# A change to a kernel

A Trainium2 kernel in raw Bass. Each change is traced through the code before it is run; then its result is given, and at the end why.

## The inputs

From the reference program:

~~~python
D_MODEL = 1024
BATCH = 1
SEQ = 512
DEPTH = 2
DEC_BATCH = 8
DEC_SEQ = 4
PAST_LEN = 512
PAGE_SIZE = 128
N_MIXERS = 2
N_ATTN_LAYERS = (DEPTH + 1) // 2
N_REC_LAYERS = DEPTH // 2
N_HEADS = 16
HEAD_DIM = D_MODEL // N_HEADS
KV_GROUPS = 2
HEADS_PER_GROUP = N_HEADS // KV_GROUPS
CMP_BLOCK = 32
CMP_STRIDE = 16
CMP_HIDDEN = 256
SEL_BLOCK = 64
SEL_TOPK = 16
WINDOW = 512
Q_BLOCK = 64
NSA_Q_COLS = N_HEADS * HEAD_DIM
NSA_KV_COLS = 6 * KV_GROUPS * HEAD_DIM
NSA_IN_COLS = NSA_Q_COLS + NSA_KV_COLS + 3 * N_HEADS
ATTN_SCALE = HEAD_DIM ** -0.5
FORCE_SCORE = 1e6
NEG_INF = -1e30
D_RNN = D_MODEL
RG_BLOCKS = 4
RG_BLOCK_DIM = D_RNN // RG_BLOCKS
RG_CONV = 4
RG_C = 8.0
D_FF = 3 * D_MODEL
FFN_CONV = 3
D_PLE = 256
ALPHA = (2 * DEPTH) ** 0.25
BETA = (8 * DEPTH) ** -0.25
LN_EPS = 1e-5
kernel_name = 'nsa_rglru_convffn_hybrid_step'
~~~

The reference program's inputs, by name, type and shape:

~~~text
x_prompt: float32 [1, 512, 1024]
x_sample: float32 [8, 4, 1024]
cache_nsa_kv: float32 [1, 40, 128, 4, 2, 64]
cache_nsa_win: float32 [1, 8, 512, 2, 2, 64]
state_rglru_h: float32 [1, 8, 1024]
state_rglru_conv: float32 [1, 8, 3, 1024]
state_ffn_conv: float32 [2, 8, 2, 6144]
page_table: int32 [8, 4]
p_prompt: float32 [2, 1, 512, 256]
p_sample: float32 [2, 8, 4, 256]
nsa_w_in: float32 [1, 1024, 1840]
nsa_w_out: float32 [1, 1024, 1024]
nsa_cmp_pe: float32 [1, 2, 32, 64]
nsa_cmp_w1: float32 [1, 2, 32, 64, 256]
nsa_cmp_b1: float32 [1, 2, 256]
nsa_cmp_w2: float32 [1, 2, 256, 64]
rg_w_in: float32 [1, 1024, 2048]
rg_conv_w: float32 [1, 4, 1024]
rg_conv_b: float32 [1, 1024]
rg_gate_a_w: float32 [1, 4, 256, 256]
rg_gate_a_b: float32 [1, 1024]
rg_gate_x_w: float32 [1, 4, 256, 256]
rg_gate_x_b: float32 [1, 1024]
rg_lambda: float32 [1, 1024]
rg_w_out: float32 [1, 1024, 1024]
ffn_w_up: float32 [2, 1024, 6144]
ffn_conv_w: float32 [2, 3, 6144]
ffn_conv_b: float32 [2, 6144]
ffn_w_down: float32 [2, 3072, 1024]
ln_mix_g: float32 [2, 1024]
ln_mix_b: float32 [2, 1024]
ln_ffn_g: float32 [2, 1024]
ln_ffn_b: float32 [2, 1024]
ple_w_proj: float32 [2, 256, 1024]
ple_w_gate: float32 [2, 1024, 1024]
~~~

## The kernel

This version passes the check below. Parts that the changes do not touch are left out, as marked.

~~~python
from contextlib import ExitStack
import numpy as np
import concourse.bass as bass
from concourse import mybir
F32 = mybir.dt.float32
F32R = mybir.dt.float32r
BF16 = mybir.dt.bfloat16
I32 = mybir.dt.int32
ALU = mybir.AluOpType
ACT = mybir.ActivationFunctionType
AX_X = mybir.AxisListType.X
P = 128
D = 1024
KT = D // P
SEQ = 512
NB, NS = 8, 4
HALF = 272
HP = 256
TOK = 2 * HALF
HD = 64
NJ = 8
# ... lines 22 to 29 left out
CH = KT * P
OPW = 4624
IN_TILES = ["kcmp", "vcmp", "ksel", "vsel", "kwin", "vwin", "gate"] + ["q"] * 8
def plan():
# ... lines 34 to 50 left out
    section("w_out", 8, lambda n: "dve", one)
# ... lines 52 to 61 left out
C0, O0, TAKER, LAST_USER, USED_UP = plan()
N_CHUNKS = len(LAST_USER)
RAWS, SLOTS, AHEAD = 2, 4, 3
# ... lines 65 to 79 left out
def build(nc, a, outs):
    ctx = ExitStack()
    with ctx:
        def sb(name, cols, dt=F32, parts=P):
            return ctx.enter_context(nc.sbuf_tensor(name, [parts, cols], dt))
# ... lines 85 to 90 stand in the diff
        X_AT = nc.sbuf_base
        X = sb("X", KT * TOK)
        PAR = sb("PAR", NPAR)
# ... lines 94 to 97 left out
        SMALL = sb("SMALL", 512)
# ... lines 99 to 101 left out
        ARENA_AT = nc.sbuf_base
        ARENA = sb("ARENA", NA)
        def over(name, base, col, cols):
            return nc.alloc_sbuf_tensor_at(name, [P, cols], F32R, offset=base + 4 * col)[:, :]
        PS = ctx.enter_context(nc.psum_tensor("PS", [P, 8, 512], F32))
        def carve(at, sizes):
            views = []
            for n in sizes:
                views.append(ARENA[:, at:at + n])
                at += n
            assert at <= NA, (at, NA)
            return views, at
        sizes = [8192, 1024, 192, 256, 256, 192, 16, 128, 2048, 1024, 1024, 1024]
        (CACHE, VM, KS, QS, KC, GT, GS, _, KT4, KR, XPR, VH_), at = carve(0, sizes)
        (W2, AT, HS, HPR, GTC), _ = carve(at, [256, 578, 1024, 128, TOK])
        at_kcz, at_kt4 = sum(sizes[:7]), sum(sizes[:8])
        KH, KL = over("KH", ARENA_AT, at_kt4 + 2048, 1024), over("KL", ARENA_AT, at_kt4 + 3072, 1024)
        VH, VL = over("VH", ARENA_AT, at_kt4 + 4096, 1024), over("VL", ARENA_AT, at_kt4 + 1024, 1024)
        SC, ZERO = KT4[:, 0:512], SMALL[:, 499:500]
        VCZ = over("VCZ", ARENA_AT, at_kt4 + 512, 512)
        KCZ = over("KCZ", ARENA_AT, at_kcz, 128)
        (PB,), _ = carve(at, [2048])
        QF = X[:, 0:NJ * SEQ].rearrange("p (j t) -> p j t", j=NJ)
# ... lines 125 to 131 stand in the diff
        SQ4 = (SQ[:, 0:TOK], SQ[:, TOK:2 * TOK], G1[:, 0:TOK], PR)
        XSUM_ = LT[:, TOK:2 * TOK]
        RES = SMALL[:, 500:501]
# ... lines 135 to 138 left out
        XH3, XL3 = t3(XH[:, 0:KT * TOK]), t3(XL[:, 0:KT * TOK])
# ... lines 140 to 149 left out
        raw_landed = [sem(f"raw_landed{i}") for i in range(RAWS)]
        hi_ready, lo_ready = sem("hi_ready"), sem("lo_ready")
        tile_done = sem("tile_done")
        act_took, dve_took = sem("act_took"), sem("dve_took")
        act_chain, dve_chain, pool_chain = sem("act_chain"), sem("dve_chain"), sem("pool_chain")
        phase_end = sem("phase_end")
        x_back = sem("x_back")
        x_landed, par_landed, page_landed = sem("x_landed"), sem("par_landed"), sem("page_landed")
        cmp_landed, cache_landed = sem("cmp_landed"), [sem("cache_landed0"), sem("cache_landed1")]
        w2_landed, st_landed, p_landed = sem("w2_landed"), sem("st_landed"), sem("p_landed")
        consts_ready = sem("consts_ready")
        xh_ready, xl_ready = sem("xh_ready"), sem("xl_ready")
        gh_ready, gl_ready = sem("gh_ready"), sem("gl_ready")
        shift_landed = sem("shift_landed")
        cs_hi, cs_lo = sem("cs_hi"), sem("cs_lo")
        kv_out, qk_hi, qk_lo, vcz_clear = sem("kv_out"), sem("qk_hi"), sem("qk_lo"), sem("vcz_clear")
        pc_scaled, pc_hi, pc_lo = sem("pc_scaled"), sem("pc_hi"), sem("pc_lo")
        ps_ready = sem("ps_ready")
        win_landed = sem("win_landed")
        hid_sum, hid_ready, w2_done, w2_took = sem("hid_sum"), sem("hid_ready"), sem("w2_done"), sem("w2_took")
        tr_done, tr_took = sem("tr_done"), sem("tr_took")
# ... lines 171 to 176 stand in the diff
        r0_ready, n_ready, ln_out, scale_set = sem("r0_ready"), sem("n_ready"), sem("ln_out"), sem("scale_set")
        v_ready, xsum_ready, pair_ready = sem("v_ready"), sem("xsum_ready"), sem("pair_ready")
        ext_free, old_in, tap0_done, gelu_done = (sem("ext_free"), sem("old_in"),
                                                                      sem("tap0_done"), sem("gelu_done"))
        prod_done = sem("prod_done")
        ph_ready, pl_ready = sem("ph_ready"), sem("pl_ready")
        y_ready = sem("y_ready")
        rec_ready, m_ready, lam_ready, sp_ready = sem("rec_ready"), sem("m_ready"), sem("lam_ready"), sem("sp_ready")
        sig_ready, a_ready, sqrt_ready, h_ready = (sem("sig_ready"), sem("a_ready"), sem("sqrt_ready"),
                                                          sem("h_ready"))
        XL_COUNT = {name: 8 * n for n, name in enumerate(("x", "ln1_0", "x1", "ln1_1"))}
        GL_COUNT = {"ffn0": 1, "ln2_0": 25, "rec": 33, "gated": 41, "ffn1": 49, "ln2_1": 73}
        XSUM = (1, 4, 5, 8)
# ... lines 190 to 202 stand in the diff
            def did(self, ins):
                self.n += 1
                ins.then_inc(self.s, 1)
            def sync(self):
                self.eng.wait_ge(self.s, self.n)
        def wait_taken(eng, o, t=None):
            who, n = taken(o)
            if t is None:
                eng.wait_ge(act_took if who == "act" else dve_took, n)
            elif who == "act":
                eng.wait_ge(act_took, 16 * t + n)
            else:
                eng.wait_ge(dve_took, 8 * t + n)
# ... lines 216 to 219 left out
        def at_phase(eng, n):
            eng.wait_ge(phase_end, 3 * n)
            if n == 1:
                eng.wait_ge(tr_done, 2)
            elif n == 2:
                eng.wait_ge(ot_done, 2)
            else:
                eng.wait_ge(tile_done, O0["rec"] if n == 3 else O0["ffn1"])
# ... lines 228 to 234 left out
        def split_lo(dve, c, t=None):
            s = c % SLOTS
            dve.wait_ge(hi_ready, dyn(c + 1, t, 24))
            nc.vector.tensor_tensor(LO[:, s * CH:(s + 1) * CH], RAW[:, (c % RAWS) * CH:(c % RAWS + 1) * CH],
# ... lines 239 to 247 stand in the diff
                    self.c += 1
        block = ctx.enter_context(nc.Block())
        @block.sync
        def _(sp):
# ... lines 252 to 257 left out
            with sp.Fori(1, N_CHUNKS // RAWS) as r:
# ... lines 259 to 262 left out
            for c in range(N_CHUNKS // RAWS * RAWS, N_CHUNKS):
# ... lines 264 to 266 left out
        def _(pool):
# ... lines 268 to 272 left out
            CR = CACHE.rearrange("p (n c) -> p n c", n=NB * PAGES)
# ... lines 274 to 299 left out
            for kv in range(2):
                pool.wait_ge(act_took, kv + 1)
                for gg in range(2):
                    for pr in range(2):
                        src = KR[gg * 64:gg * 64 + 64, kv * 512 + pr * 256:kv * 512 + pr * 256 + 256]
                        dst = XPR[pr * 64:pr * 64 + 64, kv * 512 + gg * 256:kv * 512 + gg * 256 + 256]
                        pool.dma_start(dst, src).then_inc(shift_landed, 16)
# ... lines 307 to 312 left out
            with nc.allow_non_contiguous_dma(reason="48 gates per sampled token, 4 bytes each"):
                for h in range(2):
                    for bs in range(4 * NS):
                        rows = gsc[h].rearrange("(b j s) r -> b s j r", b=4, j=NJ)[bs // NS, bs % NS]
                        pool.dma_start(rows, GTC[0:48, h * HALF + HP + bs:h * HALF + HP + bs + 1]).then_inc(gate_dma, 16)
# ... lines 318 to 320 left out
            CA = CACHE.rearrange("p (k b n c) -> p k b n c", k=2, b=4, n=PAGES)
            def load_cache(hb):
                for bb in range(4):
                    b = 4 * hb + bb
                    for n in range(PAGES):
                        pg = pool.value_load(PAGE[0:1, b * PAGES + n:b * PAGES + n + 1], min_val=0,
# ... lines 327 to 343 stand in the diff
                base_a = taken(O0[f"ffn{layer}"])[1] - 1
                at_phase(pool, ph)
                pool.dma_start(ST[:, :], a["ffn_state"][layer]).then_inc(st_landed, 16)
# ... lines 347 to 393 left out
        def _(act):
            s = nc.scalar
            chain = Chain(act, act_chain)
            splits = Splits(act, split_hi)
            act.wait_ge(x_landed, 16)
            for k in range(KT):
                s.activation(XH3[:, k, :], X3[:, k, :], ACT.Copy).then_inc(xh_ready, 1)
                if k in (0, 1, 2):
# ... lines 402 to 407 stand in the diff
                for b in range(NB):
                    ins = s.activation(out[:, b], CR[:, b * PAGES:(b + 1) * PAGES, kv], ACT.Copy)
                    if b < NB - 1:
                        chain.did(ins)
                ins.then_inc(cs_hi, 1)
            def cmp_hi_prompt(kv, dst):
                out = dst[:, 4096:OPW].rearrange("p (m c) -> p m c", m=8)
# ... lines 415 to 420 left out
            for n in range(15):
                act.wait_ge(tile_done, n + 1)
                o = banks(n)
                if n < 2:
                    for h in range(2):
                        dst = KR[:, n * 512:(n + 1) * 512].rearrange("p (r m h c) -> p h c m r", r=2, m=8, h=2)
                        chain.did(s.activation(dst[:, h], o[:, h, 0:HP].rearrange("p (c m r) -> p c m r", m=8, r=2),
                                               ACT.Copy))
                elif n < 6:
                    at = {2: 0, 3: 2, 4: 1, 5: 3}[n] * SEQ
                    chain.did(s.activation(KT4[:, at:at + SEQ].rearrange("p (h t) -> p h t", h=2),
# ... lines 432 to 434 left out
                else:
# ... lines 436 to 440 left out
                    qs = QS.rearrange("p (h b j s) -> p h b j s", h=2, b=4, j=NJ)
# ... lines 442 to 446 left out
                splits.after(n)
# ... lines 448 to 455 left out
            for n in range(8):
                kv, hh = n // 4, (n // 2) % 2
                o = O0["cmp"] + n
# ... lines 459 to 465 left out
                else:
                    act.wait_ge(hid_sum, n // 2 + 1)
                    bt = SMALL[:, 8 + n // 2:9 + n // 2]
                    hs = HS[:, hh * 512:(hh + 1) * 512].rearrange("p (r c) -> p r c", c=32)[:, :, 0:NC]
                    hp = HPR[:, hh * 64:(hh + 1) * 64].rearrange("p (r c) -> p r c", c=32)[:, :, 0:NC]
                    chain.did(s.activation(hs, hs, ACT.Gelu_apprx_tanh, bias=bt))
                    s.activation(hp, hp, ACT.Gelu_apprx_tanh, bias=bt).then_inc(hid_ready, 1)
                splits.after(o)
                if n == 3:
# ... lines 475 to 479 left out
                    s.activation(GT, PS[:, 5, 64:256], ACT.Copy).then_inc(w2_took, 1)
                    s.activation(VH.rearrange("p (h c) -> p h c", h=2), PS[:, 6:8, :], ACT.Copy).then_inc(tr_took, 1)
# ... lines 482 to 488 left out
                if n == 7:
# ... lines 490 to 493 left out
                    for r in range(4):
                        ins = s.activation(VCZ[32 * r:32 * r + 32, 64 * r:64 * r + 64],
# ... lines 496 to 507 left out
            P4 = PB.rearrange("p (u r k) -> p u r k", u=2, r=2)
            PT3 = PT.rearrange("p (r k) -> p r k", r=2)
            def exps(u):
# ... lines 511 to 514 left out
                for r in range(2):
                    c = 2 * (u % 2) + r
                    ins = s.activation(P4[:, u % 2, r, 0:w], PS[:, c, 0:w], ACT.Exp,
# ... lines 518 to 521 left out
            def cmp_exp(i):
                act.wait_ge(sc_masked, i + 1)
                s.activation(SC, SC, ACT.Exp).then_inc(pc_ready, 1)
            def cmp_hi_part(i):
# ... lines 526 to 562 stand in the diff
                hb, gg = v // 2, v % 2
                act.wait_ge(negmax_ready, u + 1)
                act.wait_ge(pt_done, transposed(u))
                nm = lambda r: SMALL[:, 24 + r:25 + r]
                sm = lambda r: SMALL[:, 32 + r:33 + r]
                for r in range(2):
                    chain.did(s.activation(P4[:, u % 2, r, :], PS[:, 2 * (u % 2) + r, :], ACT.Exp, bias=nm(1 + r), accum_out=sm(1 + r)))
# ... lines 570 to 574 left out
                s.activation(PT3[:, 1, :], PS[:, 5, :], ACT.Copy).then_inc(pt_act, 1)
                if gg == 1:
                    act.wait_ge(ot_done, hb + 1)
                    xo = XH3[:, :, hb * HALF + HP:(hb + 1) * HALF].rearrange("p j (b s) -> p b j s", b=4)
                    s.activation(xo, PS[:, 4, 0:P].rearrange("p (b j s) -> p b j s", b=4, j=NJ), ACT.Copy)\
                        .then_inc(ot_hi, 1)
            act.wait_ge(ot_hi, 18)
            s.activation(SMALL[:, 509:510], SMALL[:, 1:2], ACT.Copy).then_inc(phase_end, 1)
            for k in range(8):
                act.wait_ge(tile_done, O0["w_out"] + k + 1)
                splits.after(O0["w_out"] + k)
# ... lines 586 to 598 left out
            def tail(layer):
                if layer == 0:
                    s.activation(SMALL[:, 508:509], SMALL[:, 1:2], ACT.Copy).then_inc(gh_ready, 1)
                ln(2 * layer, XH3, xh_ready)
                base = O0[f"ffn{layer}"]
                nb = 48 * layer
                at_a = taken(base)[1] - 1
                c_start = splits.c
                with act.Fori(0, 3) as t:
                    for n in range(16):
# ... lines 609 to 617 left out
                        splits.after(base + n, t)
# ... lines 619 to 625 left out
                    for n in range(8):
                        act.wait_ge(tile_done, 24 * t + (base + 16 + n + 1))
                        splits.after(base + 16 + n, t)
                    splits.c = c_start
                splits.c = c_start + 72
# ... lines 631 to 634 left out
                for k in range(KT):
# ... lines 636 to 642 left out
                    if layer == 0:
                        act.wait_ge(y_ready, k + 1)
                        s.activation(XH3[:, k, :], X3[:, k, :], ACT.Copy).then_inc(xh_ready, 1)
# ... lines 646 to 671 left out
            for n in range(8):
                o = O0["rec"] + n
# ... lines 674 to 683 left out
                splits.after(o)
# ... lines 685 to 687 left out
            for n in range(8):
                o = O0["rgate"] + 2 * n
# ... lines 690 to 696 left out
                splits.after(o + 1)
# ... lines 698 to 704 left out
            for n in range(8):
                o = O0["gbr"] + n
# ... lines 707 to 713 left out
                splits.after(o)
                act.wait_ge(prod_done, GATED0 + n + 1)
                s.activation(GH3[:, n, :], REC3[:, n, :], ACT.Copy).then_inc(gh_ready, 1)
            for k in range(8):
                act.wait_ge(tile_done, O0["rg_out"] + k + 1)
                splits.after(O0["rg_out"] + k)
# ... lines 720 to 722 left out
        def _(dve):
            v = nc.vector
            chain = Chain(dve, dve_chain)
            splits = Splits(dve, split_lo)
            def sub_lo(dst, full, hi, s):
                return v.tensor_tensor(dst, full, hi.bitcast(F32), ALU.subtract).then_inc(s, 1)
            dve.wait_ge(x_landed, 16)
            for k in range(KT):
                dve.wait_ge(xh_ready, k + 1)
                sub_lo(XL3[:, k, :], X3[:, k, :], XH3[:, k, :], xl_ready)
# ... lines 733 to 738 stand in the diff
                view = lambda t: t[:, 0:4096].rearrange("p (m b n c) -> p b n m c", m=16, b=NB, n=PAGES)
                for b in range(NB):
                    ins = v.tensor_tensor(view(dst)[:, b], CR[:, b * PAGES:(b + 1) * PAGES, kv],
                                          view(hi)[:, b].bitcast(F32), ALU.subtract)
# ... lines 743 to 745 left out
            def cmp_lo_prompt(kv, hi, dst, piece):
                dve.wait_ge(cs_hi, piece + 1)
                view = lambda t: t[:, 4096:OPW].rearrange("p (m c) -> p m c", m=8)
                for gg in range(2):
                    cols = slice(gg * 32, gg * 32 + 32)
                    chain.did(v.tensor_tensor(view(dst)[:, :, cols],
                                              XPR[:, kv * 512 + gg * 256:kv * 512 + gg * 256 + 256]
                                              .rearrange("p (m c) -> p m c", m=8),
                                              view(hi)[:, :, cols].bitcast(F32), ALU.subtract))
                v.tensor_tensor(view(dst)[:, :, 64:66], par("pe", kv * 16, 16).rearrange("p (m c) -> p m c", m=8),
                                view(hi)[:, :, 64:66].bitcast(F32), ALU.subtract).then_inc(cs_lo, 1)
            for n in range(15):
                dve.wait_ge(tile_done, n + 1)
                splits.after(n)
# ... lines 760 to 768 left out
            v.tensor_copy(KCZ, ZERO.to_broadcast([P, 128])).then_inc(vcz_clear, 1)
            chain.sync()
            def q_lo(at):
                for j in range(at, at + 4):
                    dve.wait_ge(qk_hi, j + 2)
                    sub_lo(QL[:, j, :], QF[:, j, :], QH[:, j, :], qk_lo)
            for n in range(8):
                kv, hh = n // 4, (n // 2) % 2
                o = O0["cmp"] + n
                b = 2 * (o % 2)
                if n % 2:
# ... lines 780 to 784 left out
                    rows = lambda ap: ap.rearrange("p (r c) -> p r c", c=32)
                    chain.did(v.tensor_tensor(rows(HS[:, hh * 512:(hh + 1) * 512])[:, :, 0:NC],
                                              rows(AT[:, 0:512])[:, :, 0:NC],
                                              rows(PS[:, b, :])[:, :, 1:32], ALU.add))
                    chain.did(v.tensor_tensor(rows(HPR[:, hh * 64:(hh + 1) * 64])[:, :, 0:NC],
                                              rows(AT[:, 512:576])[:, :, 0:NC],
                                              rows(PS[:, b + 1, 0:64])[:, :, 1:32], ALU.add))
# ... lines 792 to 797 left out
                splits.after(o)
                if n == 3:
                    dve.wait_ge(w2_took, 1)
                    for gg in range(2):
                        rows = slice(64 * gg, 64 * gg + 64)
                        v.tensor_tensor(KCZ[rows, 64 + 32 * gg:96 + 32 * gg], PS[rows, 5, 0:32],
                                        KCZ[rows, 32 * gg:32 * gg + 32].bitcast(F32), ALU.subtract).then_inc(qk_lo, 1)
# ... lines 805 to 807 left out
                    sub_lo(hv(VL), PS[:, 6:8, :], hv(VH), qk_lo)
                if n == 5:
                    dve.wait_ge(qk_hi, 1)
                    sub_lo(KL, KT4[:, 0:1024], KH, qk_lo)
                    dve.wait_ge(qk_lo, 8)
                    v.tensor_copy(VCZ, ZERO.to_broadcast([P, 512])).then_inc(vcz_clear, 1)
            q_lo(4)
            dve.wait_ge(w2_took, 2)
            for r in range(4):
                v.tensor_tensor(VCZ[32 * r:32 * r + 32, 256 + 64 * r:320 + 64 * r],
                                PS[32 * r:32 * r + 32, 5, 64 * (r % 2):64 * (r % 2) + 64],
                                VCZ[32 * r:32 * r + 32, 64 * r:64 * r + 64].bitcast(F32), ALU.subtract).then_inc(qk_lo, 1)
            dve.wait_ge(consts_ready, 1)
            g0 = GT[:, 0:48].rearrange("p (h r) -> p h r", r=3)[:, :, 0:1]
            dve.wait_ge(dve_took, 4)
            v.tensor_scalar(g0, g0, SMALL[:, 0:1], None, ALU.mult).then_inc(phase_end, 1)
            at_phase(dve, 1)
            SCL = SMALL[:, 168:174]
            P4 = PB.rearrange("p (u r k) -> p u r k", u=2, r=2)
            sc3 = SC.rearrange("p (h c) -> p h c", c=32)
            def neg_max(u):
                w = P * (u // 16 + 1)
                dve.wait_ge(s_done, u + 1)
# ... lines 831 to 852 stand in the diff
                    dve.wait_ge(pct_done, i)
                chain.did(v.tensor_tensor(sc3, PS[:, 7, :].rearrange("p (h c) -> p h c", c=32),
                                          CMASK[:, 32 * i:32 * i + 32].unsqueeze(1).to_broadcast([P, 16, 32]), ALU.add))
# ... lines 856 to 859 left out
                v.tensor_tensor(sc3, sc3, mx.unsqueeze(2).to_broadcast([P, 16, 32]), ALU.subtract)\
                    .then_inc(sc_masked, 1)
            def cmp_scale(i):
# ... lines 863 to 866 left out
                chain.did(v.reciprocal(sm, sm))
                chain.sync()
                chain.did(v.tensor_tensor(sm, sm, GT[:, 48 * i:48 * i + 48].rearrange("p (h r) -> p h r", r=3)[:, :, 0],
                                          ALU.mult))
                chain.sync()
                v.tensor_tensor(sc3, sc3, sm.unsqueeze(2).to_broadcast([P, 16, 32]), ALU.mult).then_inc(pc_scaled, 1)
            def cmp_lo_part(i):
                dve.wait_ge(pc_hi, i + 1)
# ... lines 875 to 909 stand in the diff
            chain.did(v.memset(PMS, 0.0))
            chain.sync()
# ... lines 912 to 917 stand in the diff
                mb = PS[:, 6, :]
                w0 = PS[:, 2 * (u % 2) + 1, 0:4]
                chain.did(v.tensor_tensor(w0, w0, SMASK[:, 4:8], ALU.add))
# ... lines 921 to 926 left out
                chain.did(v.tensor_reduce(nm[:, 1:3], PS[:, 2 * (u % 2):2 * (u % 2) + 2, :], AX_X, ALU.max, negate=True))
                chain.did(v.tensor_reduce(nm2, PMS[:, 32:96].rearrange("p (r c) -> p r c", r=2)[:, :, 0:4], AX_X, ALU.max, negate=True))
                chain.sync()
# ... lines 930 to 936 stand in the diff
                sums = SMALL[:, 32:37]
                chain.did(v.tensor_tensor(sums[:, 1:3], sums[:, 1:3], sums[:, 3:5], ALU.add))
                chain.sync()
                sc = SCL[:, 0:3]
                chain.did(v.reciprocal(sc, sums[:, 0:3]))
                chain.sync()
                if vv == 0:
# ... lines 944 to 950 stand in the diff
                o3 = OTMP[:, 0:192].rearrange("p (r d) -> p r d", r=3)
                chain.did(v.tensor_copy(o3, PS[:, 7, 0:192].rearrange("p (r d) -> p r d", r=3)))
                chain.sync()
                chain.did(v.tensor_tensor(o3[:, 1:3, :], o3[:, 1:3, :], PS[:, 2 * (u % 2):2 * (u % 2) + 2, 0:HD], ALU.add))
                chain.sync()
                chain.did(v.tensor_tensor(o3, o3, sc.unsqueeze(2).to_broadcast([P, 3, HD]), ALU.mult))
# ... lines 957 to 961 left out
                dve.wait_ge(o_ready, vv + 1)
                if gg == 1:
                    dve.wait_ge(ot_hi, 16 + hb + 1)
                    xo = lambda t: t[:, :, hb * HALF + HP:(hb + 1) * HALF].rearrange("p j (b s) -> p b j s", b=4)
                    sub_lo(xo(XL3), PS[:, 4, 0:P].rearrange("p (b j s) -> p b j s", b=4, j=NJ), xo(XH3), ot_lo)
# ... lines 967 to 969 left out
            def residual(name):
                for k in range(KT):
                    o = O0[name] + k
# ... lines 973 to 984 left out
                    splits.after(o)
            residual("w_out")
# ... lines 987 to 1008 left out
            def centre(idx):
                for k in range(KT):
                    v.tensor_tensor(halves(X3[:, k, :]), halves(X3[:, k, :]), PS[:, 4:6, 0:HALF], ALU.subtract)\
# ... lines 1012 to 1016 left out
            def lo_part(k, outh, outl, sem_h, h0, sem_l):
                dve.wait_ge(sem_h, h0 + k + 1)
                sub_lo(outl[:, k, :], X3[:, k, :], outh[:, k, :], sem_l)
# ... lines 1020 to 1103 left out
            def ln_proj(idx, layer):
                dve.wait_ge(mean_done, idx + 1)
                dve.wait_ge(dve_took, taken(O0[f"proj{layer}"] - 1)[1])
                centre(idx)
                for k in range(2):
                    dve.wait_ge(tile_done, O0[f"proj{layer}"] + k + 1)
# ... lines 1110 to 1172 left out
            for n in range(8):
# ... lines 1174 to 1191 left out
                for h in range(2):
                    rows = RCV[:, SEQ + 3 + 28 * h:SEQ + 31 + 28 * h].rearrange("p (b c) -> p b c", b=4)[:, :, 0:4]
# ... lines 1194 to 1256 left out
        def _(pe):
            mm, tr = nc.tensor.matmul, nc.tensor.transpose
            def wt(ring, c, k):
                at = (c % SLOTS) * CH + k * P
# ... lines 1261 to 1263 left out
            def tile(o, c, ks, xh, xl, x0, rows=P, t=None, each=None):
# ... lines 1265 to 1267 left out
                for n, k in enumerate(ks):
                    if each:
                        each(n)
                    for w, parts in ((wt(HI, c, k), (xh, xl)), (wt(LO, c, k), (xh,))):
                        for x in parts:
                            for h in range(2):
                                first = n == 0 and w is not None and x is xh and parts[-1] is xl
                                last = n == len(ks) - 1 and len(parts) == 1
                                ins = mm(PS[0:rows, b + h, 0:HALF], w[:, 0:rows], x[:, x0 + n, h * HALF:(h + 1) * HALF],
                                         start=first, stop=last)
                ins.then_inc(tile_done, 1)
            for n in range(15):
                tile(n, C0["w_in"] + n, range(KT), XH3, XL3, 0, rows=48 if n == 6 else P,
                     each=(lambda k: pe.wait_ge(xl_ready, k + 1)) if n == 0 else None)
            for n in range(8):
                o, c = O0["cmp"] + n, C0["cmp"] + n
# ... lines 1284 to 1289 left out
                rows = lambda ap, m: ap[:, 0:4096].rearrange("p (g m c) -> p g m c", g=2, m=8)[:, :, m, :]
                pro = lambda ap, m: ap[:, 4096 + 66 * m:4096 + 66 * m + 66]
                for m in range(8):
                    for w, parts in ((wt(HI, c, m), (h_, l_)), (wt(LO, c, m), (h_,))):
                        for x in parts:
                            first, last = m == 0 and x is h_ and len(parts) == 2, m == 7 and len(parts) == 1
                            mm(PS[:, b, :].rearrange("p (g c) -> p g c", g=2), w, rows(x, m), start=first, stop=last)
                            ins = mm(PS[:, b + 1, 0:66], w, pro(x, m), start=first, stop=last)
                ins.then_inc(tile_done, 1)
                if n == 3:
                    pe.wait_ge(hid_ready, 2)
                    pe.wait_ge(w2_landed, 16)
                    for gg in range(2):
                        for hh in range(2):
                            mm(PS[64 * gg:64 * gg + 64, 4, 0:256], W2[:, hh * 64:hh * 64 + 64],
                               HS[:, hh * 512 + gg * 256:hh * 512 + gg * 256 + 256], start=hh == 0, stop=hh == 1)
                    for gg in range(2):
                        for hh in range(2):
                            ins = mm(PS[64 * gg:64 * gg + 64, 5, 0:32], W2[:, hh * 64:hh * 64 + 64],
                                     HPR[:, hh * 64 + gg * 32:hh * 64 + gg * 32 + 32], start=hh == 0, stop=hh == 1)
                    ins.then_inc(w2_done, 1)
                    pe.wait_ge(consts_ready, 1)
                    for i in range(4):
                        c0 = (i // 2) * HALF + P * (i % 2)
                        tr(PS[:, 5, 64 + 48 * i:112 + 48 * i], GTC[0:48, c0:c0 + P], IDENT[0:48, 0:48])
                    for r in range(2):
                        for kt in range(4):
                            ins = tr(PS[:, 6 + r, kt * P:(kt + 1) * P],
                                     KT4[:, (2 + r) * SEQ + kt * P:(2 + r) * SEQ + (kt + 1) * P], IDENT[:, :])
# ... lines 1319 to 1322 left out
            for b in range(NB):
                for gg in range(2):
                    for hh in range(2):
                        mm(PS[0:32, 6 + b // 4, (b % 4) * P + gg * HD:(b % 4) * P + gg * HD + HD],
                           HS[:, hh * 512 + gg * 256 + b * 32:hh * 512 + gg * 256 + b * 32 + 32],
                           W2[:, 128 + hh * 64:128 + hh * 64 + 64], start=hh == 0, stop=hh == 1)
            for r in range(4):
                for gg in range(2):
                    for hh in range(2):
                        ins = mm(PS[32 * r:32 * r + 32, 5, gg * HD:gg * HD + HD],
                                 HPR[:, hh * 64 + gg * 32:hh * 64 + gg * 32 + 32],
                                 W2[:, 128 + hh * 64:128 + hh * 64 + 64], start=hh == 0, stop=hh == 1)
# ... lines 1335 to 1337 left out
            for r, (row, tl) in enumerate(((32, 3), (64, 5))):
                for b in range(NB):
                    ins = mm(PS[row:row + 4, 4 + 2 * r + b // 4, (b % 4) * P:(b % 4 + 1) * P],
                             KS[:, tl * 32 + 4 * b:tl * 32 + 4 * b + 4], IDENT[:, :], start=True, stop=True)
            ins.then_inc(tr_done, 1)
            at_phase(pe, 1)
# ... lines 1344 to 1350 stand in the diff
                    pe.wait_ge(p_ready, u - 1)
                for r in range(2):
                    b = 2 * (u % 2) + r
                    for n, (q, k) in enumerate(((QH, KH), (QH, KL), (QL, KH))):
                        mm(PS[:, b, 0:w], q[rows, j, i * P:(i + 1) * P], k[rows, r * SEQ:r * SEQ + w],
                           start=n == 0, stop=False)
                    ins = mm(PS[:, b, w - P:w], IDENTB[:, :], DMASK[:, :], start=False, stop=True)
                ins.then_inc(s_done, 1)
            def trans(u, r, w):
                for kt in range(w // P):
                    ins = tr(PS[:, 4 + r, kt * P:(kt + 1) * P], P4[:, u % 2, r, kt * P:(kt + 1) * P], IDENT[:, :])
                return ins
            def cmp_scores(i):
                for j in range(NJ):
                    for n, (q, k) in enumerate(((QH, 0), (QH, 64), (QL, 0))):
                        ins = mm(PS[:, 7, 64 * j:64 * j + 64], q[:, j, i * P:(i + 1) * P], KCZ[:, k:k + 64],
# ... lines 1367 to 1373 left out
            def cmp_values(n):
                pe.wait_ge(pc_lo, n // 4 + 1)
                if n >= 2:
# ... lines 1377 to 1401 stand in the diff
            scores(1)
            cmp_trans(0)
            for u in range(64):
                for r in range(2):
                    pe.wait_ge(ps_ready, 2 * u + r + 1)
                    if u:
                        pe.wait_ge(pt_dve, 2 * u - 1 + r)
# ... lines 1409 to 1423 stand in the diff
                hb, gg = vv // 2, vv % 2
                rows = slice(64 * gg, 64 * gg + 64)
                pe.wait_ge(cache_landed[hb], 16 * (20 - 4 * hb))
                if hb:
                    pe.wait_ge(win_landed, 64)
                pe.wait_ge(p_ready, u - 1)
                if vv == 0:
                    pe.wait_ge(ot_lo, 16)
                for bb in range(4):
                    b = 4 * hb + bb
                    out = slice(32 * bb, 32 * bb + 32)
                    qb = QS[rows, 32 * b:32 * b + 32]
                    for r in range(2):
                        mm(PS[out, 2 * (u % 2) + r, :].rearrange("p (n c) -> p n c", n=PAGES), qb,
                           CA[rows, r, bb, :, 0:P], start=True, stop=True)
                    mm(PS[out, 6, 0:32], qb, KC[rows, 32 * b:32 * b + 32], start=True, stop=True)
                    for r in range(2):
                        ins = mm(PS[out, 6, 32 * (r + 1):32 * (r + 1) + 4], qb,
                                 KS[rows, (2 + 2 * r) * 32 + 4 * b:(2 + 2 * r) * 32 + 4 * b + 4], start=True, stop=True)
                ins.then_inc(s_done, 1)
                pe.wait_ge(p_ready, u + 1)
                pe.wait_ge(pt_act, transposed(u))
                pe.wait_ge(pt_dve, transposed(u))
# ... lines 1447 to 1449 left out
                pe.wait_ge(pt_act, transposed(u + 1))
                pe.wait_ge(pt_dve, transposed(u + 1))
                if vv:
                    pe.wait_ge(o_ready, vv)
                ptm = OTMP[:, 256:384]
                for bb in range(4):
                    b = 4 * hb + bb
                    out = slice(32 * bb, 32 * bb + 32)
                    cols = slice(b * P + gg * HD, b * P + gg * HD + HD)
                    mm(PS[out, 7, 0:HD], ptm[0:32, out], VM[0:32, cols], start=True, stop=True)
                    for r in range(2):
                        ob = PS[out, 7, HD * (r + 1):HD * (r + 2)]
                        new = slice(32 * (r + 1), 32 * (r + 1) + 4)
                        for n in range(PAGES):
                            mm(ob, PT3[:, r, n * P + 32 * bb:n * P + 32 * bb + 32],
                               CA[:, r, bb, n, P + gg * HD:P + gg * HD + HD], start=n == 0, stop=n == PAGES - 1)
                        ins = mm(PS[out, 2 * (u % 2) + r, 0:HD], ptm[new, out], VM[new, cols], start=True, stop=True)
                ins.then_inc(pv_done, 1)
                if gg == 1:
                    pe.wait_ge(o_ready, vv + 1)
                    tr(PS[:, 4, 0:P], OS[:, 0:P], IDENT[:, :]).then_inc(ot_done, 1)
                    pe.wait_ge(ot_lo, 16 + hb + 1)
            pe.wait_ge(ot_lo, 18)
            for n in range(8):
                tile(O0["w_out"] + n, C0["w_out"] + n, range(KT), XH3, XL3, 0)
            def stat(bank, src, first, last):
                for h in range(2):
                    ins = mm(PS[:, bank + h, 0:HALF], ONES[:, :], src[:, h * HALF:(h + 1) * HALF], start=first, stop=last)
# ... lines 1478 to 1488 left out
            def tail(layer):
                ln_sums(2 * layer)
                base, c0 = O0[f"ffn{layer}"], C0[f"ffn{layer}"]
                xl0, gl0 = XL_COUNT[f"ln1_{layer}"], GL_COUNT[f"ffn{layer}"]
                with pe.Fori(0, 3) as t:
                    for n in range(16):
                        tile(base + n, c0 + n, range(KT), XH3, XL3, 0, t=t,
# ... lines 1496 to 1499 left out
                pc, po = C0[f"proj{layer}"], O0[f"proj{layer}"]
# ... lines 1501 to 1534 left out
def lay_out(x):
# ... lines 1536 to 1544 left out
    w_out = z["nsa_w_out"][0].reshape(16, HD, D)[heads].reshape(D, D)
# ... lines 1546 to 1581 left out
    cache_win = np.concatenate([wk, wv], axis=3).reshape(NB, P, 1024)
# ... lines 1583 to 1630 left out
~~~

## The check

Each version is built for the chip and then run in the instruction-level simulator with its race detector on. The run must end, and the outputs must be finite and agree with the reference within bounds. A version can fail by a data race, a semaphore race, a deadlock, NaN or inf, wrong values, a read of memory that it has not written, or a refusal by the build. The simulator fills memory that was never written with NaN and refuses most reads of bytes that still belong to an earlier tile.

## Change 1, to the kernel above

~~~diff
--- before.py
+++ after.py
@@ -85,6 +85,7 @@
         def sem(name):
             return ctx.enter_context(nc.semaphore(name))
         RAW = sb("RAW", RAWS * CH)
+        RING_AT = nc.sbuf_base
         HI, LO = sb("HI", SLOTS * CH, F32R), sb("LO", SLOTS * CH, F32R)
         XH, XL = sb("XH", OPW, F32R), sb("XL", OPW, F32R)
         GH, GL = sb("GH", OPW, F32R), sb("GL", OPW, F32R)
@@ -125,7 +126,9 @@
         QH = GH[:, 0:NJ * SEQ].rearrange("p (j t) -> p j t", j=NJ)
         QL = GL[:, 0:NJ * SEQ].rearrange("p (j t) -> p j t", j=NJ)
         PCH, PCL = GH[:, 4096:4608], GL[:, 4096:4608]
-        PTS = over("PTS", X_AT, 0, 4096).rearrange("p (u s r k) -> p u s r k", u=2, s=2, r=2)
+        PTSH = over("PTSH", RING_AT, 0, 8192).rearrange("p (b r k q) -> p b r k q", b=2, r=2, k=4)
+        PTSL = [over("PTSL0", ARENA_AT, 4096, 4096).rearrange("p (r k q) -> p r k q", r=2, k=4),
+                over("PTSL1", X_AT, 0, 4096).rearrange("p (r k q) -> p r k q", r=2, k=4)]
         PT, OS, OTMP = XPR, VH_[:, 0:512], VH_[:, 512:896]
         (PP, SQ, RS, LT, PRAW), at_ln = carve(0, [KT * TOK, 2 * TOK, TOK, 2 * TOK, 2 * TOK])
         (EXT, CV, G1, PR, ST, CS), _ = carve(at_ln, [4 * U, 4 * U, U, TOK, 48 * 16, 48 * 18])
@@ -171,6 +174,7 @@
         out_dma, gate_dma = sem("out_dma"), sem("gate_dma")
         sc_done, sc_masked, pc_ready, pct_done = sem("sc_done"), sem("sc_masked"), sem("pc_ready"), sem("pct_done")
         s_done, negmax_ready, p_ready = sem("s_done"), sem("negmax_ready"), sem("p_ready")
+        c_ready = sem("c_ready")
         pt_done, pt_act, pt_dve, pv_done = sem("pt_done"), sem("pt_act"), sem("pt_dve"), sem("pv_done")
         o_ready, ot_done, ot_hi, ot_lo = sem("o_ready"), sem("ot_done"), sem("ot_hi"), sem("ot_lo")
         mean_done, d_ready, sq_ready, var_done = sem("mean_done"), sem("d_ready"), sem("sq_ready"), sem("var_done")
@@ -190,13 +194,20 @@
         PROD0 = (2, 2 + 24 + 8 + 2)
         GATED0 = 26
         EXT0 = (4, 4 + 48 + 4)
-        def sums_of(n, gg):
-            rows = PS[64 * gg:64 * gg + 64, 6 + n % 2, :]
-            return rows.rearrange("p (j g t) -> p j g t", j=2, g=2)[:, :, gg, :]
-        def heads_of(x, n, gg):
-            j, i = 2 * (n % 4), n // 4
+        def unit(u):
+            n = u // 4
+            return n // 4, 4 * ((n % 4) // 2) + u % 4, n % 2
+        def sums_of(n):
+            gg = n % 2
+            return PS[64 * gg:64 * gg + 64, 6 + n % 2, :].rearrange("p (j t) -> p j t", j=4)
+        def heads_of(x, n):
+            i, j, gg = unit(4 * n)
             c0 = (i // 2) * HALF + P * (i % 2)
-            return x[64 * gg:64 * gg + 64, j:j + 2, c0:c0 + P]
+            return x[64 * gg:64 * gg + 64, j:j + 4, c0:c0 + P]
+        def side_by_side(dst, u, r):
+            return dst[:, r, 0:u // 16 + 1, (u % 4) * P:(u % 4 + 1) * P]
+        def block_of(u, r):
+            return PS[:, 4 + r, 0:P * (u // 16 + 1)].rearrange("p (k t) -> p k t", t=P)
         class Chain:
             def __init__(self, eng, s):
                 self.eng, self.s, self.n = eng, s, 0
@@ -239,9 +250,9 @@
                                     HI[:, s * CH:(s + 1) * CH].bitcast(F32), ALU.subtract).then_inc(lo_ready, 1)
         class Splits:
             def __init__(self, eng, fn):
-                self.eng, self.fn, self.c = eng, fn, 0
+                self.eng, self.fn, self.c, self.cap = eng, fn, 0, N_CHUNKS
             def after(self, o, t=None):
-                upto = (USED_UP[o] if o >= 0 else 0) + AHEAD
+                upto = min((USED_UP[o] if o >= 0 else 0) + AHEAD, self.cap)
                 while self.c < upto:
                     if self.c < N_CHUNKS:
                         self.fn(self.eng, self.c, t)
@@ -327,17 +338,28 @@
                                              max_val=a["cache_sel"].shape[0] // P - 1)
                         pool.dma_start(CA[:, 0, bb, n, :], a["cache_sel"][bass.ds(pg * P, P), :])\
                             .then_inc(cache_landed[hb], 16)
-                    if hb == 0:
-                        pool.dma_start(CACHE[:, 4096 + bb * 1024:4096 + (bb + 1) * 1024], a["cache_win"][b])\
-                            .then_inc(cache_landed[hb], 16)
             pool.wait_ge(cs_lo, 4)
             load_cache(0)
             pool.wait_ge(kv_out, 32)
             g.memset(SMALL[:, 501:502], 0.0).then_inc(phase_end, 1)
             pool.dma_start(outs["win_old"], a["win_copy"]).then_inc(out_dma, 16)
-            pool.wait_ge(pv_done, 64)
+            P4 = PB.rearrange("p (u r k) -> p u r k", u=2, r=2)
+            for u in range(64):
+                i, j, gg = unit(u)
+                w = P * (i + 1)
+                pool.wait_ge(c_ready, u + 1)
+                for r in range(2):
+                    pr = P4[:, u % 2, r, 0:w]
+                    c = 160 + 2 * (u % 2) + r
+                    g0 = 48 * i + 3 * (2 * j + gg) + 1 + r
+                    g.tensor_scalar(pr, pr, SMALL[:, c:c + 1], GT[:, g0:g0 + 1], ALU.mult, ALU.mult).then_inc(ps_ready, 1)
+            pool.wait_ge(pv_done, 15)
+            for bb in range(4):
+                pool.dma_start(CACHE[:, 4096 + bb * 1024:4096 + (bb + 1) * 1024], a["cache_win"][bb])\
+                    .then_inc(cache_landed[0], 16)
+            pool.wait_ge(pv_done, 16)
             pool.dma_start(X[:, :], a["x"]).then_inc(x_back, 16)
-            pool.wait_ge(pv_done, 66)
+            pool.wait_ge(pv_done, 18)
             load_cache(1)
             g.memset(SMALL[:, 502:503], 0.0).then_inc(phase_end, 1)
             def tail(layer, ph):
@@ -402,6 +424,7 @@
                     splits.c = k
                     split_hi(act, k)
             splits.c = 3
+            splits.cap = C0["w_out"]
             CR = CACHE.rearrange("p (n v m c) -> p n v m c", n=NB * PAGES, v=2, m=16)
             def cmp_hi(kv, dst):
                 out = dst[:, 0:4096].rearrange("p (m b n c) -> p b n m c", m=16, b=NB, n=PAGES)
@@ -526,37 +549,37 @@
                 act.wait_ge(pct_done, i + 1)
                 s.activation(PCH, PS[:, 6, :], ACT.Copy).then_inc(pc_hi, 1)
             def out_hi(n):
-                act.wait_ge(pv_done, 4 * n + 4)
-                for gg in range(2):
-                    ins = s.activation(heads_of(XH3, n, gg), sums_of(n, gg), ACT.Copy)
-                    if gg == 0:
-                        chain.did(ins)
-                ins.then_inc(ot_hi, 1)
+                act.wait_ge(pv_done, n + 1)
+                s.activation(heads_of(XH3, n), sums_of(n), ACT.Copy).then_inc(ot_hi, 1)
             cmp_exp(0)
             exps(0)
             exps(1)
             cmp_hi_part(0)
             for u in range(64):
-                w = P * (u // 16 + 1)
-                if u >= 2:
-                    act.wait_ge(pv_done, u - 1)
+                n = u // 4
+                if u % 4 == 0 and n >= 2:
+                    act.wait_ge(pv_done, n - 1)
                 for r in range(2):
                     act.wait_ge(pt_done, 2 * u + r + 1)
-                    s.activation(PTS[:, u % 2, 0, r, 0:w], PS[:, 4 + r, 0:w], ACT.Copy).then_inc(pt_act, 1)
+                    s.activation(side_by_side(PTSH[:, n % 2], u, r), block_of(u, r), ACT.Copy).then_inc(pt_act, 1)
                 if u < 62:
                     exps(u + 2)
-                if u % 4 == 0 and u:
-                    out_hi(u // 4 - 1)
+                if u % 4 == 1 and n:
+                    out_hi(n - 1)
                 if u % 16 == 10 and u < 48:
                     cmp_exp(u // 16 + 1)
-                if u % 16 == 15 and u < 48:
-                    cmp_hi_part(u // 16 + 1)
+                if u % 16 == 0 and u:
+                    cmp_hi_part(u // 16)
             out_hi(15)
             PMS = SC[:, 0:96]
             for v in range(4):
                 u = 64 + v
+                if v == 1:
+                    act.wait_ge(pv_done, 16)
+                    splits.cap = N_CHUNKS
+                    splits.after(O0["w_out"] - 1)
                 if v == 2:
-                    act.wait_ge(pv_done, 66)
+                    act.wait_ge(pv_done, 18)
                     for bb in range(4):
                         act.dma_start(CACHE[:, 4096 + bb * 1024:4096 + (bb + 1) * 1024], a["cache_win"][4 + bb])\
                             .then_inc(win_landed, 16)
@@ -733,6 +756,7 @@
                 if k in (0, 1, 2):
                     split_lo(dve, k)
             splits.c = 3
+            splits.cap = C0["w_out"]
             CR = CACHE.rearrange("p (n v m c) -> p n v m c", n=NB * PAGES, v=2, m=16)
             def cmp_lo(kv, hi, dst, piece):
                 dve.wait_ge(cs_hi, piece + 1)
@@ -831,22 +855,10 @@
                 nm = SMALL[:, 16 + 2 * (u % 2):18 + 2 * (u % 2)]
                 v.tensor_reduce(nm, PS[:, 2 * (u % 2):2 * (u % 2) + 2, 0:w], AX_X, ALU.max, negate=True)\
                     .then_inc(negmax_ready, 1)
-            def gate_over_sum(u):
-                w = P * (u // 16 + 1)
+            def one_over_sum(u):
                 dve.wait_ge(p_ready, u + 1)
-                c = SMALL[:, 160 + 2 * (u % 2):162 + 2 * (u % 2)]
-                chain.did(v.reciprocal(c, SMALL[:, 64 + 2 * (u % 2):66 + 2 * (u % 2)]))
-                chain.sync()
-                g0 = 48 * (u // 16) + 3 * (u % 16) + 1
-                chain.did(v.tensor_tensor(c, c, GT[:, g0:g0 + 2], ALU.mult))
-                chain.sync()
-                if w == P:
-                    pr = P4[:, u % 2, :, 0:w]
-                    v.tensor_tensor(pr, pr, c.unsqueeze(2).to_broadcast([P, 2, w]), ALU.mult).then_inc(ps_ready, 2)
-                else:
-                    for r in range(2):
-                        pr = P4[:, u % 2, r, 0:w]
-                        v.tensor_scalar(pr, pr, c[:, r:r + 1], None, ALU.mult).then_inc(ps_ready, 1)
+                v.reciprocal(SMALL[:, 160 + 2 * (u % 2):162 + 2 * (u % 2)],
+                             SMALL[:, 64 + 2 * (u % 2):66 + 2 * (u % 2)]).then_inc(c_ready, 1)
             def cmp_mask(i):
                 dve.wait_ge(sc_done, i + 1)
                 if i:
@@ -875,35 +887,30 @@
                 sub_lo(PCL, PS[:, 6, :], PCH, pc_lo)
             def out_lo(n):
                 dve.wait_ge(ot_hi, n + 1)
-                for gg in range(2):
-                    ins = v.tensor_tensor(heads_of(XL3, n, gg), sums_of(n, gg), heads_of(XH3, n, gg).bitcast(F32),
-                                          ALU.subtract)
-                    if gg == 0:
-                        chain.did(ins)
-                ins.then_inc(ot_lo, 1)
+                sub_lo(heads_of(XL3, n), sums_of(n), heads_of(XH3, n), ot_lo)
             cmp_mask(0)
             neg_max(0)
             neg_max(1)
             cmp_scale(0)
-            gate_over_sum(0)
+            one_over_sum(0)
             cmp_lo_part(0)
             for u in range(64):
-                w = P * (u // 16 + 1)
+                n = u // 4
                 if u < 63:
-                    gate_over_sum(u + 1)
+                    one_over_sum(u + 1)
                 for r in range(2):
                     dve.wait_ge(pt_act, 2 * u + r + 1)
-                    sub_lo(PTS[:, u % 2, 1, r, 0:w], PS[:, 4 + r, 0:w], PTS[:, u % 2, 0, r, 0:w], pt_dve)
+                    sub_lo(side_by_side(PTSL[n % 2], u, r), block_of(u, r), side_by_side(PTSH[:, n % 2], u, r), pt_dve)
                 if u < 62:
                     neg_max(u + 2)
-                if u % 4 == 0 and u:
-                    out_lo(u // 4 - 1)
+                if u % 4 == 1 and n:
+                    out_lo(n - 1)
                 if u % 16 == 10 and u < 48:
                     cmp_mask(u // 16 + 1)
                 if u % 16 == 11 and u < 48:
                     cmp_scale(u // 16 + 1)
-                if u % 16 == 15 and u < 48:
-                    cmp_lo_part(u // 16 + 1)
+                if u % 16 == 0 and u:
+                    cmp_lo_part(u // 16)
             out_lo(15)
             PT3 = PT.rearrange("p (r k) -> p r k", r=2)
             PMS = SC[:, 0:96]
@@ -912,6 +919,9 @@
             for vv in range(4):
                 u = 64 + vv
                 hb, gg = vv // 2, vv % 2
+                if vv == 2:
+                    splits.cap = N_CHUNKS
+                    splits.after(O0["w_out"] - 1)
                 dve.wait_ge(s_done, u + 1)
                 if vv:
                     dve.wait_ge(pt_done, transposed(u))
@@ -930,7 +940,7 @@
                 chain.did(v.tensor_reduce(nm[:, 0:1], PMS[:, 0:32], AX_X, ALU.max, negate=True))
                 v.tensor_tensor(nm[:, 1:3], nm[:, 1:3], nm2, ALU.min).then_inc(negmax_ready, 1)
                 dve.wait_ge(pt_done, transposed(u + 1))
-                dve.wait_ge(pv_done, u)
+                dve.wait_ge(pv_done, 16 + vv)
                 chain.did(v.tensor_copy(OTMP[0:96, 256:384], PS[0:96, 6, 128:256]))
                 v.tensor_copy(PT3[:, 0, :], PS[:, 4, :]).then_inc(pt_dve, 1)
                 dve.wait_ge(p_ready, u + 1)
@@ -944,7 +954,7 @@
                     dve.wait_ge(gate_dma, 16 * 34)
                 chain.did(v.tensor_tensor(sc, sc, GS[:, 6 * hb + 3 * gg:6 * hb + 3 * gg + 3], ALU.mult))
                 chain.sync()
-                dve.wait_ge(pv_done, u + 1)
+                dve.wait_ge(pv_done, 16 + vv + 1)
                 if gg == 0:
                     if hb:
                         dve.wait_ge(ot_done, hb)
@@ -1344,7 +1354,7 @@
             P4 = PB.rearrange("p (u r k) -> p u r k", u=2, r=2)
             PT3 = PT.rearrange("p (r k) -> p r k", r=2)
             def scores(u):
-                i, j, gg = u // 16, (u // 2) % NJ, u % 2
+                i, j, gg = unit(u)
                 w = P * (i + 1)
                 rows = slice(64 * gg, 64 * gg + 64)
                 if u >= 2:
@@ -1377,25 +1387,23 @@
                     pe.wait_ge(ot_lo, n - 1)
                 if n % 4 == 3:
                     pe.wait_ge(sc_masked, min(n // 4 + 2, 4))
-                for hh in range(4):
-                    at = PS[:, 6 + n % 2, hh * P:(hh + 1) * P]
+                jq = (n % 4) // 2
+                at = PS[:, 6 + n % 2, :].rearrange("p (b e t) -> p b e t", b=2, e=2)
+                for e in range(2):
                     for m, (v0, pc) in enumerate(((0, PCH), (256, PCH), (0, PCL))):
-                        v0 += P * (hh // 2)
-                        mm(at, VCZ[:, v0:v0 + P], pc[:, (n % 4) * P:(n % 4 + 1) * P],
-                           start=m == 0 and hh == 0, stop=False)
-            def values(u):
-                n = u // 4
-                at = PS[:, 6 + n % 2, (u % 4) * P:(u % 4 + 1) * P]
-                kts = u // 16 + 1
-                if u % 4 == 0:
-                    cmp_values(n)
-                pe.wait_ge(pt_dve, 2 * u + 2)
+                        mm(at[:, :, e, :], VCZ[:, v0 + P * e:v0 + P * e + P],
+                           pc[:, 2 * jq * P:(2 * jq + 2) * P].rearrange("p (b t) -> p b t", b=2),
+                           start=m == 0 and e == 0, stop=False)
+            def values(n):
+                at = PS[:, 6 + n % 2, :]
+                kts = n // 4 + 1
+                pe.wait_ge(pt_dve, 8 * n + 8)
                 for r in range(2):
                     for kt in range(kts):
                         vs = slice(r * SEQ + kt * P, r * SEQ + kt * P + P)
-                        for m, (vv, hl) in enumerate(((VH, 0), (VL, 0), (VH, 1))):
-                            ins = mm(at, vv[:, vs], PTS[:, u % 2, hl, r, kt * P:(kt + 1) * P],
-                                     start=False, stop=r == 1 and kt == kts - 1 and m == 2 and u % 4 == 3)
+                        for m, (vv, pt) in enumerate(((VH, PTSH[:, n % 2]), (VL, PTSH[:, n % 2]), (VH, PTSL[n % 2]))):
+                            ins = mm(at, vv[:, vs], pt[:, r, kt, :], start=False,
+                                     stop=r == 1 and kt == kts - 1 and m == 2)
                 ins.then_inc(pv_done, 1)
             cmp_scores(0)
             scores(0)
@@ -1409,15 +1417,17 @@
                     trans(u, r, P * (u // 16 + 1)).then_inc(pt_done, 1)
                 if u < 62:
                     scores(u + 2)
-                if u:
-                    values(u - 1)
-                if u % 16 == 9 and u < 48:
+                if u % 4 == 0 and u:
+                    values(u // 4 - 1)
+                if u % 4 == 2:
+                    cmp_values(u // 4)
+                if u % 16 == 10 and u < 48:
                     pe.wait_ge(ot_lo, u // 4)
                     cmp_scores(u // 16 + 1)
-                if u % 16 == 14 and u < 48:
+                if u % 16 == 15 and u < 48:
                     pe.wait_ge(ot_lo, u // 4)
                     cmp_trans(u // 16 + 1)
-            values(63)
+            values(15)
             CA = CACHE.rearrange("p (k b n c) -> p k b n c", k=2, b=4, n=PAGES)
             for vv in range(4):
                 u = 64 + vv
~~~

### Trace

**Step 1. Inventory.**
- `RING_AT` marks the address after `RAW`.
- `PTSH` lays 8192 columns over `HI` and `LO`. `PTSL` lies over ARENA columns 4096..8191 and over X columns 0..4095.
- `c_ready` is new. `unit`, `sums_of`, `heads_of`, `side_by_side` and `block_of` re-index heads.
- `Splits` gains `cap`.
- Pool: 64 in-place `tensor_scalar` pairs, later `cache_win` loads, and new `pv_done` thresholds 15, 16, 18.
- ACT: cap set, copies into `PTSH`, `out_hi` per group, cap lifted at `v == 1`.
- DVE: cap set, reciprocal only, `PTSL` writes, cap lifted at `vv == 2`, `pv_done` 16+vv.
- PE: `unit`, strided `cmp_values`, `values(n)` on four units at once, new placement in the loop.

**Step 2. Does PTSH fit the ring?** `HI` and `LO` are SLOTS·CH = 4·1024 = 4096 columns each and contiguous, 8192 in all. `PTSH` is b·r·k·q = 2·2·4·512 = 8192. Half b=0 is `HI`, half b=1 is `LO`. `splits.cap = C0["w_out"]` keeps weights out while it lives.

**Step 3. PTSL lifetimes.** `PTSL[0]` takes r·k·q = 4096 columns of `CACHE`'s upper half, for even n. Its last reader is `values(14)`, which makes `pv_done` 15. Pool loads `cache_win` after `pv_done, 15`, so that overlay closes. `PTSL[1]` lies on X, where `QF` was. `x` returns after `pv_done, 16`, the last odd group. The q splits read `QF` before phase 1.

**Step 4. Reuse within the loop.** ACT at u=8 (n=2) waits `pv_done` 1 before writing half 0, which `values(0)` read. At n=15 it waits 14. DVE writes `PTSL` only after `pt_act` of the same unit, so it inherits that order.

**Step 5. Pool scaling.** Does anyone overwrite P4 under it? For u=0, ACT makes `p_ready`, DVE the reciprocal and `c_ready` 1, Pool two `ps_ready`. PE waits `2 * u + r + 1` before transposing. `exps(2)` follows ACT's `pt_done` waits for u=0. The reciprocal for u=2 follows `p_ready` 3, hence Pool's read of the old scalar. Both scalars are fp32 SBUF, and Pool touches no PSUM. Columns g0 = 48i+3(2j+gg)+1+r match the head order.

**Step 6. PSUM groups.** In `cmp_values`, e=0, m=0 uses `start=True` and writes blocks 0 and 2 of the bank. By the Trainium skill's PSUM page, that clears the whole bank's bits, so e=1 with `start=False` overwrites blocks 1 and 3 and then accumulates. Block 2b+e receives pair j = 4jq+2b+e, which agrees with `unit`. `values(n)` adds 512 columns, one bank.

**Step 7. Loop order.** For the first group, `cmp_values(0)` runs at u=2 and `values(0)` at u=4, while `out_hi(0)` and `out_lo(0)` follow at u=5. At u=10 PE wants `ot_lo` 2. `values(1)` ran at u=8 and DVE runs `out_lo(1)` at u=9, so it is reachable. At u=15 it wants 3, and `out_lo(2)` runs at u=13. `cmp_trans(1)` fills bank 6, read at u=16, before `cmp_values(4)` at u=18. The last, `values(15)`, follows the loop and gives `pv_done` 16. No block here.

**Step 8. Lifting the cap on ACT.** At v=1 ACT waits `pv_done, 16` and calls `splits.after(O0["w_out"] - 1)`. How many chunks is that? w_in has 15 tiles and cmp 8, one chunk each. `USED_UP` is the count of finished chunks: with `AHEAD` 3 it follows the opening three splits. So at the last cmp tile it equals `C0["w_out"]` (23), `upto` is 26, and `self.c` stands at 23. ACT must issue `split_hi` for 23, 24 and 25. The body of `plan` is left out, but this count follows from the tile and chunk numbering.

**Step 9. Are three raw chunks available?** `RAWS` is 2. `split_lo` reads `RAW[:, (c % RAWS) * CH:...]`, so chunk 25 lands in chunk 23's half. The load lines are left out. For any version free of a race, the load of 25 must follow `split_lo(23)`, which signals `lo_ready` 24. DVE's cap was also 23, so it has split none of them. Chunks 23 and 24 can be in RAW; 25 cannot land until DVE runs `split_lo(23)`. ACT's `split_hi(25)` must wait for `raw_landed`.

**Step 10. Can DVE get to split_lo(23)?** DVE lifts its cap under `if vv == 2`, after finishing vv=1. There u=65. It can pass `s_done` 66 and post `negmax_ready` 66. It then meets `dve.wait_ge(pt_done, transposed(u + 1))` and `dve.wait_ge(p_ready, u + 1)`, p_ready 66. PE likewise waits `p_ready, u + 1` before transposing unit 65. `p_ready` 66 comes from ACT's exponentials of v=1, which stand after the `if v == 1` splits in ACT's stream. The PSUM page calls the ScalarE queue strict FIFO, and the wait sits on that same stream.

The cycle is: ACT `split_hi(25)` → raw chunk 25 → `lo_ready` 24 → DVE at vv=2 → `p_ready` 66 → ACT after `split_hi(25)`.

**Step 11. Could something open the cycle?** Previously both engines split 23..25 after the last cmp tile, so DVE kept pace. Now ACT's lift comes one iteration before DVE's. Only two chunks of headroom exist and three are demanded. No other printed DVE call reaches chunk 23, since `residual("w_out")` is later still.

**Step 12. Remaining places.** The vv-phase waits 16+vv match one `pv_done` per group plus one per decode unit. Pool's 18 precedes the second cache load, and ACT's 18 precedes `win_landed`. DVE's lift after `pv_done` 18 is safe for `LO`.

**Step 13. Weighing.** The overlays, the PSUM grouping and the prompt loop hold. The decode phase should stop at its second unit on every schedule: ACT holds on raw chunk 25, DVE and PE hold on `p_ready` 66. The remaining doubt is the hidden load and `USED_UP` lines. The forecast is a deadlock.

Verdict before the run: it deadlocks (chance of passing: 8 in 100).

### Result

The version deadlocked.

~~~text
DeadlockException: Deadlock detected!
simulate(): machine quiescent with 5 timeline(s) still parked — deadlock:
  Core 0: DVE waits for PE, PE waits for ACT, ACT waits for SP, SP waits for DVE.
  The program has branches, so an instruction said to be still to come may never run.
  Core 0: DVE is stuck at I-5670 (EventSemaphore, just before kernel.py:944): pt_done (Sem154) is 129 and must be >= 130. PE I-10480 (Matmult, kernel.py:1459) would add 1, but comes 9 instructions after I-10471, where PE is stuck; 2 more instructions would add to it.
  Core 0: PE is stuck at I-10471 (EventSemaphore, just before kernel.py:1371): p_ready (Sem152) is 65 and must be >= 66. ACT I-3551 (Activation, kernel.py:595) would add 1, but comes 7 instructions after I-3543, where ACT is stuck; 2 more instructions would add to it.
  Core 0: ACT is stuck at I-3543 (EventSemaphore, just before kernel.py:244): raw_landed1 (Sem101) is 192 and must be >= 208. SP I-90 (DMACopy, kernel.py:272) adds 16 on each pass of its loop, and SP is stuck in that loop at I-16352.
  Core 0: SP is stuck at I-16352 (FusedRegOps, just before kernel.py:272): lo_ready (Sem103) is 23 and must be >= 24. DVE I-5694 (TensorTensor, kernel.py:249) would add 1, but comes 14 instructions after I-5670, where DVE is stuck; 103 more instructions would add to it.
  Core 0: PL is stuck at I-1147 (TensorLoad, kernel.py:337): pv_done (Sem157) is 17 and must be >= 18. PE I-10527 (Matmult, kernel.py:1476) would add 1, but comes 54 instructions after I-10471, where PE is stuck; 2 more instructions would add to it.
~~~

## Trying a fix

Step 10 found this cycle. raw_landed1 192 counts the odd chunks through 23, and 208 is chunk 25; SP lacks lo_ready 24, `split_lo(23)`. DVE and PE need p_ready 66 first. DVE must lift its cap at vv 1, beside ACT's v 1.

~~~diff
--- before.py
+++ after.py
@@ -920,5 +920,5 @@
                 u = 64 + vv
                 hb, gg = vv // 2, vv % 2
-                if vv == 2:
+                if vv == 1:
                     splits.cap = N_CHUNKS
                     splits.after(O0["w_out"] - 1)
~~~

DVE already reached vv 1 while ACT was parked, so `split_lo(23)` can now run, raise lo_ready to 24 and admit chunk 25. `LO` is free: vv 0 waited for pv_done 17, past the 16 of `values(15)`. `HI` is read only after `hi_ready`. Counts and space stay the same. The risk is a later fault in the decode units or the second cache load that the deadlock hid. Chance of passing: 87 in 100.

The patched version passed the check.

The pass confirms that lifting DVE's cap at `vv == 1` opens the cycle and that no second fault lay behind it in this check; the patched version was not run on a chip. The patch cures the fault and keeps every part of the change. DVE now waits for ACT's high parts of the three chunks before its work on unit 65.

## Why change 1 failed

The rule that decides is in the code: a half of `RAW` takes its next chunk only after DVE's split of the last one, and each wait holds all that follows it in its engine's stream. Before the change both engines split a chunk after the same tile, and DVE reached its split of chunk 23 without needing anything that ACT issues after its split of chunk 25. A chip would hang too; the Trainium skill's page on debugging hangs names unsatisfiable semaphore waits as a cause (not run).

The trace in hindsight. Steps 8 to 10 decided it, and they hold.

Step 11 is false: "Previously both engines split 23..25 after the last cmp tile". With `AHEAD` 3 and one chunk per tile, 23 came after cmp tile 5, 24 after tile 6, and only 25 after tile 7.

Step 8 inferred `USED_UP` and step 9 the raw loads from left-out lines; the deadlock message agrees with both. The deadlock came after all 16 prompt groups, and the patched version keeps the overlays and the loop order.

To carry over. When work fed through a shared ring is deferred on two engines, count the items the first engine takes at its restart against the ring's slots, and check that the engine that frees a slot can restart without anything the first issues later.
